# A change to a kernel

A Trainium2 kernel in raw Bass. Each change is traced through the code before it is run; then its result is given, and at the end why.

## The inputs

From the reference program:

~~~python
D_MODEL = 1024
BATCH = 1
SEQ = 1024
DEPTH = 1
DEC_BATCH = 8
DEC_SEQ = 8
PAST_LEN = 4096
PAGE_SIZE = 128
N_HEADS = 8
HEAD_DIM = 64
N_KV_HEADS = 2
GROUP = N_HEADS // N_KV_HEADS
ATTN_DIM = N_HEADS * HEAD_DIM
KV_DIM = N_KV_HEADS * HEAD_DIM
N_IDX_HEADS = 4
IDX_DIM = 64
TOPK_MAX = 256
CONV_DIM = D_MODEL - ATTN_DIM
CONV_WIDTH = 3
MIX_DIM = ATTN_DIM + CONV_DIM
D_FF = 2816
PLE_DIM = 256
ROPE_THETA = 10000.0
RMS_EPS = 1e-6
Q_BLOCK = 128
_SPLITS = (ATTN_DIM, KV_DIM, KV_DIM, N_IDX_HEADS * IDX_DIM, IDX_DIM, N_IDX_HEADS, CONV_DIM, CONV_DIM, CONV_DIM)
PROJ_DIM = ATTN_DIM + 2 * KV_DIM + N_IDX_HEADS * IDX_DIM + IDX_DIM + N_IDX_HEADS + 3 * CONV_DIM
kernel_name = 'hybrid_dsa_shortconv_macaron_step'
_drawn_inputs = setup_inputs
def setup_inputs(seed: int = 0) -> dict:
    key = jax.random.key(seed)
    ks = jax.random.split(key, 32)
    f32 = jnp.float32
    n_pages = PAST_LEN // PAGE_SIZE
    n_pool = (DEC_BATCH * n_pages * 5) // 4
    def nrm(k, shape, scale):
        return jax.random.normal(k, shape, f32) * scale
    def gain(k, shape):
        return 1.0 + 0.05 * jax.random.normal(k, shape, f32)
    page_table = jax.random.permutation(ks[0], n_pool)[:DEC_BATCH * n_pages].reshape(DEC_BATCH, n_pages).astype(jnp.int32)
    return {
        'x_prompt': nrm(ks[1], (BATCH, SEQ, D_MODEL), 1.0),
        'x_sample': nrm(ks[2], (DEC_BATCH, DEC_SEQ, D_MODEL), 1.0),
        'cache_k': nrm(ks[3], (DEPTH, n_pool, PAGE_SIZE, N_KV_HEADS, HEAD_DIM), 1.0),
        'cache_v': nrm(ks[4], (DEPTH, n_pool, PAGE_SIZE, N_KV_HEADS, HEAD_DIM), 1.0),
        'cache_idx_k': nrm(ks[5], (DEPTH, n_pool, PAGE_SIZE, IDX_DIM), 1.0),
        'state_conv': nrm(ks[6], (DEPTH, DEC_BATCH, CONV_WIDTH - 1, CONV_DIM), 1.0),
        'page_table': page_table,
        'p_prompt': nrm(ks[7], (DEPTH, BATCH, SEQ, PLE_DIM), 1.0),
        'p_sample': nrm(ks[8], (DEPTH, DEC_BATCH, DEC_SEQ, PLE_DIM), 1.0),
        'g_ffn1': gain(ks[9], (DEPTH, D_MODEL)),
        'w1_gate': nrm(ks[10], (DEPTH, D_MODEL, D_FF), D_MODEL ** -0.5),
        'w1_up': nrm(ks[11], (DEPTH, D_MODEL, D_FF), D_MODEL ** -0.5),
        'w1_down': nrm(ks[12], (DEPTH, D_FF, D_MODEL), D_FF ** -0.5),
        'g_mix': gain(ks[13], (DEPTH, D_MODEL)),
        'w_in': nrm(ks[14], (DEPTH, D_MODEL, PROJ_DIM), D_MODEL ** -0.5),
        'conv_w': nrm(ks[15], (DEPTH, CONV_WIDTH, CONV_DIM), CONV_WIDTH ** -0.5),
        'w_out': nrm(ks[16], (DEPTH, MIX_DIM, D_MODEL), MIX_DIM ** -0.5),
        'g_ffn2': gain(ks[17], (DEPTH, D_MODEL)),
        'w2_gate': nrm(ks[18], (DEPTH, D_MODEL, D_FF), D_MODEL ** -0.5),
        'w2_up': nrm(ks[19], (DEPTH, D_MODEL, D_FF), D_MODEL ** -0.5),
        'w2_down': nrm(ks[20], (DEPTH, D_FF, D_MODEL), D_FF ** -0.5),
        'g_ple': gain(ks[21], (DEPTH, D_MODEL)),
        'w_ple_gate': nrm(ks[22], (DEPTH, D_MODEL, D_MODEL), D_MODEL ** -0.5),
        'w_ple_proj': nrm(ks[23], (DEPTH, PLE_DIM, D_MODEL), PLE_DIM ** -0.5),
        'g_final': gain(ks[24], (D_MODEL,)),
    }
def setup_inputs(seed=0):
    import zlib
    import numpy as np
    out = dict(_drawn_inputs(seed))
    spreads = {}
    factors = {'g_ffn2': 3.735, 'g_ple': 7.362}
    for name, (base, spread) in spreads.items():
        noise = np.random.default_rng([zlib.crc32(name.encode()), seed]).standard_normal(out[name].shape)
        drawn = base * np.exp(spread * noise) if base else spread * noise
        out[name] = __import__('jax').numpy.asarray(drawn.astype(out[name].dtype))
    for name, factor in factors.items():
        out[name] = (out[name] * factor).astype(out[name].dtype)
    return out
~~~

## The kernel

This version passes the check below. Parts that the changes do not touch are left out, as marked.

~~~python
import numpy as np
import concourse.bass as bass
from concourse import mybir
from contextlib import ExitStack
f32, f32r, bf16, i32 = mybir.dt.float32, mybir.dt.float32r, mybir.dt.bfloat16, mybir.dt.int32
fp16 = mybir.dt.float16
ALU, ACT, AX = mybir.AluOpType, mybir.ActivationFunctionType, mybir.AxisListType
D, FF = 1024, 2816
SEQ, NB, DT = 1024, 8, 8
NS = NB * DT
T = SEQ + NS
KT, FT = D // 128, FF // 128
# ... lines 13 to 17 left out
HALF = PAST // 2
HW = HALF + DT
NEG = -3.0e38
OFF = -float(2 ** 100)
WIDTH = (576, 512)
BASE = (0, 576)
CHUNKS = ((0, 1), (2,))
CH = ((0, 288), (288, 288), (0, 512))
GROUP = (0, 0, 1)
BLOCKS = ((0, 1, 2, 3), (4, 5, 6, 7))
PARTS = (2, 2, 4)
FIRST = (NS, 0, 0)
PPOS = (0, 288 - NS, 576 - NS)
N_IN, N_OUT, N_PLE = 21, 8, 8
T_IK, T_K, T_Q, T_V, T_CONV = 2, 3, 4, 8, 9
RING, PROD = 4, 3
K_RING, V_RING = 3, 8
# ... lines 35 to 39 left out
def group(b):
    return int(b > 3)
def lcol(b):
    return NS + 128 * b if b < 4 else 128 * (b - 4)
# ... lines 44 to 50 left out
def qk_pieces(b):
    return even_pieces(128 * (b + 1), 512)
# ... lines 53 to 56 left out
def weave(main, groups, first=0, last=None):
    near = lambda i: any(e[0] == "d" for e in main[i + 1:i + 3])
    spots = [i for i, e in enumerate(main) if e[0] == "p" and not near(i)][first:last]
    at = {}
# ... lines 61 to 67 left out
class Plan:
    def __init__(self):
        self.products, self.tiles, self.first_use, self.last_use = [], [], {}, {}
# ... lines 71 to 76 left out
    def product(self, kind, w, c, *key):
        pn = len(self.products)
        self.products.append((kind, w, c, key))
        if w is not None:
            self.first_use.setdefault(w, pn)
            self.last_use[w] = pn
        return [("p", pn, j) for j in range(PARTS[c])][-1 if kind == "pj" else 0:]
# ... lines 84 to 124 left out
    def embeds(self, g, rows):
        out = []
        for m in rows:
            w = self.weight("ring", N_IN + N_OUT + m)
            for c in CHUNKS[g]:
                out += self.product("pg", w, c, m) + self.product("pj", None, c, m) + [("sq", 4, c, m)]
        return out
    def norm(self, k, c, apart=False):
        groups = [[("sums", k, c)], [("diag", k, c)], [("spread", k, c)] + [("scale", k, c, m) for m in range(4)], [("scale", k, c, m) for m in range(4, KT)]]
        return groups if apart else [e for g in groups for e in g]
    def prompt(self, blocks):
        units = [(b, r) for b in blocks for r in range(8)]
        groups = []
        for s in range(len(units) + 2):
            now, one, two = [units[i] if 0 <= i < len(units) else None for i in (s, s - 1, s - 2)]
            qk = [("qk", *now, i) for i in range(len(qk_pieces(now[0])))] if now else []
# ... lines 141 to 149 stand in the diff
    def samples(self):
        logits, slot, at = [], {}, {}
        for ch in range(16):
            for i in range(5 if ch % 4 == 3 else 4):
                slot["kq", ch, i] = len(logits)
                logits.append((ch, i))
        piece = lambda k: ("kq", *divmod(k, 4))
        put = lambda s, e: at.setdefault(s, []).append(e)
# ... lines 158 to 179 left out
        groups = [[("kl", k)] for k in range(K_RING)] + [[("ks", 0, 0)]]
# ... lines 181 to 183 left out
    def order(self):
# ... lines 185 to 190 left out
        first = self.two_chunks(0, range(FT))
        ev += first[:1] + [("sums", 0, 1), ("diag", 0, 1)] + first[1:2] + [("spread", 0, 1)] + scales(0, 1, range(KT))
        first = first[2:]
        first = weave(first, [[("ga", i)] for i in range(NB * PAGES // 2)], 1, 140)
        ev += weave(first, squares(0, 2) + [[("sums", 0, 2)]], 20, 120)
        ev += self.down(0, PAIRS - 1, 0, 1)
        last = self.down(0, PAIRS - 1, 1, 1)
        ev += last[:6] + [("sums", 1, 0), ("diag", 1, 0)] + last[6:] + [("spread", 1, 0)] + [("scale", 1, 0, m) for m in range(KT)]
        ev += [("spill", 0), ("rtab", 0), ("il", 0), ("il", 1)]
        first = weave(self.in_proj(0), self.norm(1, 1, True), 0, 2)
        side = [[("iw", 0)], [("prep",)]] + [[("isc", 2, h, 0), ("isc", 2, h + 1, 0)] for h in (0, 2)]
# ... lines 202 to 209 left out
        first = self.one_chunk(0)
        search = [[("st", j)] for j in range(10, 32)] + [[("sties", i)] for i in range(7)]
        groups = self.samples()
# ... lines 213 to 215 left out
        groups = groups[K_RING + 1:]
# ... lines 217 to 220 left out
        for i, e in enumerate((("ties", 2), ("pick", 2), ("ties", 3), ("pick", 3))):
            units[4 + i].append(e)
        first = weave(first, groups + units + [[], [("mix", 0)], [("back", 0)]], 45, -2)
        ev += weave(first, search, 2, 44)
        first = self.out_proj(0)
        ev += first[:3] + self.down(0, PAIRS - 1, 2, 1) + [("spill", 1), ("rtab", 1)]
        ev += weave(first[3:], self.norm(1, 2, True), 0, 6)
        first = weave(self.in_proj(1), [[]] + self.norm(2, 0, True) + self.norm(2, 1, True), 0, 20)
        side = [[("iw", 1)]] + [[("isc", b, h, i) for i in range(len(idx_pieces(b)))] for b in BLOCKS[1] for h in range(4)]
        side += [[("bt", "B1", j)] for j in range(EARLY // 2)] + [[("vtr", 1)]] + [[("bt", "B1", j)] for j in range(EARLY // 2, EARLY)]
        ev += weave(first, side, 26, None)
        first = self.two_chunks(1, range(FT - 2))
# ... lines 233 to 239 stand in the diff
        ev += weave(first, side + [[], [("mix", 1)], [("back", 1)]], 1, -14)
        ev += self.out_proj(1)
        first = self.two_chunks(1, range(FT - 2, FT))
        ev += weave(first, self.norm(2, 2, True), 0, 8) + self.down(1, PAIRS - 1, 0) + self.down(1, PAIRS - 1, 1)
        first = self.one_chunk(1)
        side = squares(3, 0) + self.norm(3, 0, True) + squares(3, 1) + self.norm(3, 1, True) + [[("pe", 0)], [("pe", 1)]]
        ev += weave(first, side, 16, 90)
        first = self.embeds(0, range(4))
        ev += first[:2] + self.down(1, PAIRS - 1, 2, 3) + weave(first[2:], self.norm(3, 2, True), 0, 6)
        ev += self.embeds(1, range(N_PLE))
        first = self.embeds(0, range(4, N_PLE))
        first = weave(first, self.norm(4, 2, True) + [[("y", 2)]], 0, 7)
# ... lines 252 to 255 left out
    def with_weights(self, events):
# ... lines 257 to 264 left out
        def split():
# ... lines 266 to 312 left out
    def n(self, kind, *key):
        return self.count[kind][key]
# ... lines 315 to 362 left out
def program(nc, t_in, t_out, x_spill, idx_flat):
    plan = Plan()
    events, products, n, total = plan.events, plan.products, plan.n, plan.total
# ... lines 366 to 368 left out
    with ctx:
        def at(name, shape, dt, offset):
            return nc.alloc_sbuf_tensor_at(name, shape, dt, offset=16512 + offset)
        def sem(name):
            return ctx.enter_context(nc.semaphore(name))
        XA, XNA, XB, XNB, H, P, FREE = 63488, 81920, 118784, 135168, 167936, 180736, 197120
# ... lines 375 to 403 left out
        tb = [at(f"tb{i}", [128, WIDTH[0]], f32, 47104 + 2304 * i) for i in range(4)]
        rope = [at(f"rope{g}", [128, 2, WIDTH[g]], f32, 56320) for g in range(2)]
        x = [at("xa", [128, KT, WIDTH[0]], f32, XA), at("xb", [128, KT, WIDTH[1]], f32, XB)]
        attn = [at("attn_a", [128, 4, WIDTH[0]], f32, XA), at("attn_b", [128, 4, WIDTH[1]], f32, XB)]
# ... lines 408 to 414 left out
        sq = [at(f"sq{s}", [128, 512], f32, FREE + 2048 * s) for s in range(3)]
        ssq = [at("ssq_a", [128, WIDTH[0]], f32, FREE + 6144), at("ssq_b", [128, WIDTH[1]], f32, FREE + 8448)]
        diag_free, diag_h = at("diag", [128, 4, 128], f32, FREE + 10496), at("diag_h", [128, 4, 128], f32, 60928)
        sel_raw = at("sel_raw", [128, 2, 256], f32, FREE + 12544)
        iqT = [at("iqT_a", [128, 2, WIDTH[0]], f32, H), at("iqT_b", [128, 2, WIDTH[1]], f32, H + 3584)]
# ... lines 420 to 426 stand in the diff
        ik_s = at("ik_s", [128, NS], f32, P + 15360)
        K_hi = [at("K_hi0", [128, 2, 256], f32r, P + 2048), at("K_hi1", [128, 2, 256], f32r, P + 10240)]
        PTs = [at(f"PTs{s}", [128, 2, 128], f32, P + 6144 + 1024 * s) for s in range(2)]
# ... lines 430 to 449 left out
        equal = [at("equal_a", [128, 512], bf16, XNA + 17152), at("equal_b", [128, 1024], bf16, FREE + 13312)]
        ties = [at("ties_a", [128, 512], fp16, XNA + 18176), at("ties_b", [128, 1024], fp16, XNB + 28928)]
        Sx = [[at(f"Sx_a{s}", [128, 512], f32, XNA + 2048 * s) for s in range(2)], [at(f"Sx_b{s}", [128, 1024], f32, XNB + 4096 * s) for s in range(2)]]
# ... lines 453 to 460 stand in the diff
        Sa = [at(f"Sa{s}", [128, 1024 + NS * s], f32, FREE + 4096 * s) for s in range(2)]
        qs_hi, qs_lo, qs_f = [at(name, [128, 4, 192], dt, XNA + o) for name, dt, o in (("qs_hi", f32r, 25088), ("qs_lo", f32r, 28160), ("qs_f", f32, 28160))]
        Oc = at("Oc", [128, 4, 128], f32, XNA + 31232)
        wide = at("wide", [128, 4, 128], f32, XNA + 33280)
        new_f = at("new_f", [128, NB, DT], f32, XNA + 35328)
        mask_new = at("mask_new", [128, NS], bf16, XNA + 35584)
# ... lines 467 to 478 left out
        ps = ctx.enter_context(nc.psum_tensor("ps", [128, 8, 512], f32))
# ... lines 480 to 490 left out
        x_loaded = [[sem(f"x_loaded{c}{j}") for j in range(2)] for c in range(3)]
        loaded, hi_done, lo_done = [sem(f"loaded{s}") for s in range(2)], sem("hi_done"), sem("lo_done")
        prod_done, silu_done, hmul_done, hhi_done, h_ready = sem("prod_done"), sem("silu_done"), sem("hmul_done"), sem("hhi_done"), sem("h_ready")
        down_done, acc_done = sem("down_done"), sem("acc_done")
        sq_done, ssq_done, sums_done, rms_done, recip_done = sem("sq_done"), sem("ssq_done"), sem("sums_done"), sem("rms_done"), sem("recip_done")
        diag_done, spread_done, xnf_done, xn_hi_done = sem("diag_done"), sem("spread_done"), sem("xnf_done"), sem("xn_hi_done")
        xn_pool, xn_dve = sem("xn_pool"), sem("xn_dve")
        idx_gathered, idx_loaded = sem("idx_gathered"), [sem(f"idx_loaded{s}") for s in range(2)]
        x_spilled, rope_loaded = [sem(f"x_spilled{g}") for g in range(2)], [sem(f"rope_loaded{g}") for g in range(2)]
        in_act, in_dve, rope_mul, rope_done = sem("in_act"), sem("in_dve"), sem("rope_mul"), sem("rope_done")
        k_hi_done, k_ready, k_stored, stored = sem("k_hi_done"), sem("k_ready"), sem("k_stored"), sem("stored")
        conv_step, conv_summed, conv_done = sem("conv_step"), sem("conv_summed"), sem("conv_done")
        iw_t, iw_copied, prep_zero, prep_done, wm_t, wm_ready = sem("iw_t"), sem("iw_copied"), sem("prep_zero"), sem("prep_done"), sem("wm_t"), sem("wm_ready")
        idx_mm, idx_relu, idx_acc = sem("idx_mm"), sem("idx_relu"), sem("idx_acc")
        si_mm, si_relu, si_w, si_evac, s0_pad = sem("si_mm"), sem("si_relu"), sem("si_w"), sem("si_evac"), sem("s0_pad")
        v_t, v_copied, masks_ready = sem("v_t"), sem("v_copied"), sem("masks_ready")
        top_step, smask_ready = sem("top_step"), sem("smask_ready")
        s_cand_ready, s_signs_added, b_cand_ready, b_signs_added = sem("s_cand_ready"), sem("s_signs_added"), sem("b_cand_ready"), sem("b_signs_added")
        q_hi_done, q_ready, qs_step, qs_ready = sem("q_hi_done"), sem("q_ready"), sem("qs_step"), sem("qs_ready")
        qk_done, smax_done, max_step, nb_done, exp_done, ri_done, dg_done = sem("qk_done"), sem("smax_done"), sem("max_step"), sem("nb_done"), sem("exp_done"), sem("ri_done"), sem("dg_done")
        tr_done, pt_done, pv_done, inv_done, o_done = sem("tr_done"), sem("pt_done"), sem("pv_done"), sem("inv_done"), sem("o_done")
        kv_loaded = [sem(f"kv_loaded{s}") for s in range(K_RING)]
        K_hi_done, K_ready, s_mm, s_evac, s_step, s_nbias, s_exp = sem("K_hi_done"), sem("K_ready"), sem("s_mm"), sem("s_evac"), sem("s_step"), sem("s_nbias"), sem("s_exp")
        s_tr, s_pt, s_pv, s_ov, s_lowest, s_weight = sem("s_tr"), sem("s_pt"), sem("s_pv"), sem("s_ov"), sem("s_lowest"), sem("s_weight")
        s_diag, s_spread, s_wide, s_o = sem("s_diag"), sem("s_spread"), sem("s_wide"), sem("s_o")
        mix_hi, mixa_ready, mixc_ready = sem("mix_hi"), sem("mixa_ready"), sem("mixc_ready")
        x_back, wo_added = [[sem(f"x_back{g}{j}") for j in range(4)] for g in range(2)], sem("wo_added")
        pe_loaded, pe_hi_done, pe_ready = [sem(f"pe_loaded{g}") for g in range(2)], sem("pe_hi_done"), sem("pe_ready")
        sig_done, pmul_done, ple_done, y_stored = sem("sig_done"), sem("pmul_done"), sem("ple_done"), sem("y_stored")
# ... lines 520 to 535 left out
        def q_rows(u):
            return slice(64 * (u % 2), 64 * (u % 2) + 64), u // 2
# ... lines 538 to 540 left out
        def _(sp):
            dma = sp.dma_start
            def load(l):
                slot, name = plan.items[l]
                if name[0] == "w":
                    tile = plan.tiles[name[1]]
                    src = t_in["w_ring"][tile[1]] if tile[0] == "ring" else t_in[f"w{tile[1] + 1}_gu"][tile[2], tile[3]]
                elif name[0] == "d":
                    src = t_in[f"w{name[1] + 1}_d"][2 * name[3] + name[4]].rearrange("p (k n) -> p k n", k=KT)
                else:
                    src = t_in["w_pp"][name[1]]
# ... lines 552 to 556 left out
            def begin():
# ... lines 558 to 590 left out
            def product(pn, half):
                kind, w, c, key = products[pn]
                if kind != "in" or half < PARTS[c] - 1 or c == 0:
                    return
                t, g = key[0], GROUP[c]
                cols = slice(BASE[g], BASE[g] + WIDTH[g])
                first = FIRST[CHUNKS[g][0]]
                if t == T_IK:
                    sp.wait_ge(rope_done, n("rope", t, c))
                    if g == 0:
                        dma(t_out["ik"][:, 0:NS], ik_s[0:64, :]).then_inc(stored, 16)
                    at_ = 128 * BLOCKS[g][0]
                    dma(t_out["ik"][:, BASE[g] + first:BASE[g] + WIDTH[g]], ikT[0:64, at_:at_ + WIDTH[g] - first]).then_inc(stored, 16)
                elif t == T_K:
                    sp.wait_ge(rope_done, n("rope", t, c))
                    dma(t_out["k"][:, cols], tb[2][:, 0:WIDTH[g]]).then_inc(k_stored, 16)
                elif t == T_V:
                    sp.wait_ge(in_act, n("in_act", pn))
                    dma(t_out["v"][:, cols], vT[g][:, :]).then_inc(stored, 16)
                elif t == N_IN - 1 and g == 1:
                    sp.wait_ge(conv_done, total("conv"))
                    dma(t_out["conv"], conv_new[:, :, :]).then_inc(stored, 16)
# ... lines 613 to 641 left out
            does = {"begin": begin, "ld": next_load, "ga": gather, "il": index_keys, "spill": spill, "rtab": rope_table, "p": product,
# ... lines 643 to 647 left out
            sp.wait_ge(stored, 16 * 6)
            sp.wait_ge(y_stored, 96)
        @block.gpsimd
        def _(pool):
            g_ = nc.gpsimd
            def begin():
                g_.memset(ones[:, :], 1.0)
                g_.memset(eps[:, :], 1e-6).then_inc(memset_done, 1)
                g_.memset(iqbd[:, :, :], 0.0).then_inc(prep_zero, 1)
            def split(l):
                slot, name = plan.items[l]
                pool.wait_ge(hi_done, l + 1)
                g_.tensor_tensor(lo[slot][:, :, :], raw[l % 2][:, :, :], hi[slot][:, :, :].bitcast(f32), ALU.subtract).then_inc(lo_done, 1)
            def scale(k, c, m):
                if k < 4 and m in POOL_LO:
# ... lines 663 to 687 stand in the diff
                g_.memset(qs_f[:, :, :], 0.0).then_inc(qs_step, 1)
                pool.wait_ge(qs_step, 1)
                for gg in range(4):
                    for h in range(2):
                        for b in range(2):
                            src = attn[0][64 * h:64 * h + 64, gg, 0:NS].rearrange("p (q b t) -> p q b t", b=2, t=DT)
                            last = g_.tensor_copy(qs_f[64 * h:64 * h + 64, :, 128 * b + 32 * h + 8 * gg:128 * b + 32 * h + 8 * gg + 8], src[:, :, b, :])
                last.then_inc(qs_step, 1)
                pool.wait_ge(qs_step, 2)
                g_.tensor_copy(qs_hi[:, :, :], qs_f[:, :, :]).then_inc(qs_step, 1)
                pool.wait_ge(qs_step, 3)
                g_.tensor_tensor(qs_lo[:, :, :], qs_f[:, :, :], qs_hi[:, :, :].bitcast(f32), ALU.subtract).then_inc(qs_ready, 1)
            def keys(ch, i):
# ... lines 701 to 703 left out
                g_.tensor_tensor(kv_kr[s][:, :, :], kv_k[s], K_hi[(k - 1) % 2][:, :, :].bitcast(f32), ALU.subtract).then_inc(K_ready, 1)
            def mix(g):
                for j in range(4):
                    pool.wait_ge(mix_hi, 8 * g + 2 * j + 2)
                    g_.tensor_tensor(xn_lo[g][:, 4 + j, :], convf[g][:, j, :], xn_hi[g][:, 4 + j, :].bitcast(f32), ALU.subtract).then_inc(mixc_ready, 1)
            def embed(g):
                for kt in range(2):
# ... lines 711 to 717 stand in the diff
                    does[e[0]](*e[1:])
        @block.scalar
        def _(act):
            A = nc.scalar.activation
            def begin():
                act.dma_start(x[0][:, 4:8, own(0)], t_in["x_in"][:, 4:8, 0:CH[0][1]]).then_inc(x_loaded[0][1], 16)
                act.dma_start(x[0][:, 4:8, own(1)], t_in["x_in"][:, 4:8, CH[1][0]:WIDTH[0]]).then_inc(x_loaded[1][1], 16)
                for dst, src in ((ptab[:, :], "page_table"), (conv_st[:, :, :, :], "conv_state"), (wgt[:, :, :], "wgt_sel"),
                                 (bits[:, :], "bits"), (sel_raw[:, :, :], "sel")):
                    act.dma_start(dst, t_in[src]).then_inc(rest_loaded, 16)
                for j in range(2):
                    act.dma_start(x[1][:, 4 * j:4 * j + 4, :], t_in["x_in"][:, 4 * j:4 * j + 4, BASE[1]:T]).then_inc(x_loaded[2][j], 16)
            def split(l):
# ... lines 731 to 735 left out
                elif name[0] == "d":
# ... lines 737 to 741 left out
                    if pair == 0 and (f, g) in ((0, 1), (1, 0)):
                        side = 0 if f == 0 else 1
# ... lines 744 to 750 left out
            def square(k, c, m):
# ... lines 752 to 764 left out
            def sums(k, c):
# ... lines 766 to 772 left out
            def scale(k, c, m):
# ... lines 774 to 777 left out
            def product(pn, half):
                kind, w, c, key = products[pn]
                if half < PARTS[c] - 1:
                    return
                g, z = GROUP[c], bank(pn, c)
                if kind == "gate":
                    f, j = key
                    u = n("unit", f, j, c)
                    act.wait_ge(prod_done, pn + 1)
                    if j:
                        act.wait_ge(hmul_done, n("unit", f, j - 1, c))
                    A(silu[g][:, own(c)], z, ACT.Silu).then_inc(silu_done, 1)
                elif kind == "up":
                    f, j = key
                    u = n("unit", f, j, c)
                    act.wait_ge(hmul_done, u)
                    A(h_hi[g][h_at(c, j % 2)], z, ACT.Copy).then_inc(hhi_done, 1)
                elif kind == "pg":
                    m, = key
                    act.wait_ge(prod_done, pn + 1)
                    if m:
                        act.wait_ge(ple_done, n("pj", m - 1, c))
                    A(silu[g][:, own(c)], z, ACT.Sigmoid).then_inc(sig_done, 1)
                elif kind == "in":
                    projected(pn, key[0], c, g, z)
            def projected(pn, t, c, g, z):
                o, k = CH[c]
                if t < T_V:
# ... lines 806 to 809 left out
                    if t == T_IK:
                        for q in range(2):
                            A(zt[64 * q:64 * q + 64, own(c)], z[0:64], ACT.Copy)
                        A(iwT[g][64:96, own(c)], z[64:96], ACT.Copy)
                    for q in range(4):
                        src = (32 * (q ^ 1)) % (64 if t == T_IK else 128)
                        last = A(swp[32 * q:32 * q + 32, own(c)], z[src:src + 32], ACT.Copy)
                    last.then_inc(in_act, 1)
                    if t == T_K:
                        first, at_ = FIRST[c], PPOS[c]
# ... lines 820 to 826 stand in the diff
                    A(vT[g][:, own(c)], z, ACT.Copy).then_inc(in_act, 1)
                elif conv_part(t)[1] == 0:
                    act.wait_ge(prod_done, pn + 1)
                    if t == T_CONV:
# ... lines 831 to 833 left out
                    A(tb[0][:, own(c)], z, ACT.Copy).then_inc(in_act, 1)
            def index_logits(b, h, i):
# ... lines 836 to 839 left out
                A(rl[group(b)][:, q % 2, 0:k], ps[:, 3 + q % 2, 0:k], ACT.Relu).then_inc(idx_relu, 1)
# ... lines 841 to 847 left out
            def sample_scores(kc):
                act.wait_ge(si_w, kc + 1)
                if kc == 0:
                    act.wait_ge(xnf_done, n("scale", 1, 1, KT - 1))
                half, o, k = (kc // 4, (kc % 4) * 512, 512) if kc < 8 else (1, HALF, DT)
                A(S0[64 * half:64 * half + 64, o:o + k], ps[64 * half:64 * half + 64, 7, 0:k], ACT.Copy).then_inc(si_evac, 1)
            def sample_signs(j):
                act.wait_ge(s_cand_ready, j + 1)
                A(s_hits[:, COUNTED:HW], S0[:, COUNTED:HW], ACT.Sign, bias=s_cands[:, j:j + 1].bitcast(f32), scale=-1.0,
                  accum_out=s_extra[:, 0:1]).then_inc(s_signs_added, 1)
            def signs(name, j):
                if name != "A":
                    b, q = SEARCH[name][1], 32 * (name == "B2") + j + 1
                    act.wait_ge(b_cand_ready, q)
                    A(hits_of(name, j)[b][:, :], sc(b), ACT.Sign, bias=b_cands[:, j:j + 1].bitcast(f32), scale=-1.0,
                      accum_out=b_extra[:, 0:1]).then_inc(b_signs_added, 1)
            def values(g):
                act.wait_ge(v_t, g + 1)
# ... lines 866 to 880 stand in the diff
                g, s = group(b), r % 2
                u, k = n("pv", b, r), 128 * (b + 1)
                act.wait_ge(nb_done, u)
                A(Sx[g][s][:, 0:k], Sx[g][s][:, 0:k], ACT.Exp, bias=nb[:, s:s + 1], scale=0.125, accum_out=rs[:, s:s + 1]).then_inc(exp_done, 1)
            def transposed(b, r, i):
                g = group(b)
                o, k = page_groups(b)[i]
                if i == 0:
# ... lines 889 to 891 left out
                    A(dg[:, r % 2, :], ident[:, 0, :], ACT.Copy, scale=ri[:, r % 2:r % 2 + 1]).then_inc(dg_done, 1)
                act.wait_ge(tr_done, n("ptr", b, r, i))
                wait(act, pv_done, n("pv", b, r) - 2)
                A(PT[g][r % 2][:, o:o + k, :].rearrange("p a b -> p (a b)"), ps[:, 6, 0:128 * k], ACT.Copy).then_inc(pt_done, 1)
# ... lines 896 to 931 left out
            does = {"begin": begin, "sp": split, "sq": square, "sums": sums, "scale": scale, "p": product, "isc": index_logits, "st": sample_signs, "bt": signs,
# ... lines 933 to 938 left out
        def _(dve):
# ... lines 940 to 945 left out
            def begin():
                dve.wait_ge(consts_loaded, 32)
            def square(k, c, m):
# ... lines 949 to 956 left out
            def sums(k, c):
# ... lines 958 to 960 left out
            def diagonals(k, c):
# ... lines 962 to 967 left out
            def scale(k, c, m):
# ... lines 969 to 976 left out
            def product(pn, half):
                kind, w, c, key = products[pn]
                if half < PARTS[c] - 1:
                    return
                g, z = GROUP[c], bank(pn, c)
                if kind == "up":
                    f, j = key
                    u = n("unit", f, j, c)
                    dve.wait_ge(silu_done, u)
                    dve.wait_ge(prod_done, pn + 1)
                    v.tensor_tensor(z, silu[g][:, own(c)], z, ALU.mult).then_inc(hmul_done, 1)
                    dve.wait_ge(hhi_done, u)
                    v.tensor_tensor(h_lo[g][h_at(c, j % 2)], z, h_hi[g][h_at(c, j % 2)].bitcast(f32), ALU.subtract).then_inc(h_ready, 1)
                elif kind == "out":
                    m, = key
                    dve.wait_ge(x_back[g][m // 2], 16)
                    dve.wait_ge(prod_done, pn + 1)
                    v.tensor_tensor(x[g][:, m, own(c)], z, x[g][:, m, own(c)], ALU.add).then_inc(wo_added, 1)
                elif kind == "pj":
                    m, = key
                    dve.wait_ge(sig_done, n("pg", m, c))
                    dve.wait_ge(prod_done, pn + 1)
                    v.tensor_tensor(z, silu[g][:, own(c)], z, ALU.mult).then_inc(pmul_done, 1)
                    dve.wait_ge(pmul_done, n("pj", m, c))
                    v.tensor_tensor(x[g][:, m, own(c)], z, x[g][:, m, own(c)], ALU.add).then_inc(ple_done, 1)
                elif kind == "in":
                    if key[0] < T_V:
# ... lines 1004 to 1010 stand in the diff
                if t == 0:
                    dve.wait_ge(rope_loaded[g], 16)
                if t == T_K + 2:
                    dve.wait_ge(k_ready, CHUNKS[g][-1] + 1)
# ... lines 1015 to 1023 left out
                if t == T_IK:
                    first, at_ = FIRST[c], PPOS[c]
# ... lines 1026 to 1083 left out
            def prepare():
# ... lines 1085 to 1087 left out
                for h in range(4):
                    for b2 in range(2):
                        src = iqT[0][64 * (h % 2):64 * (h % 2) + 64, h // 2, 0:NS].rearrange("p (pr b t) -> p pr b t", b=2, t=DT)
                        v.tensor_copy(iqbd[64 * b2:64 * b2 + 64, :, 32 * b2 + 8 * h:32 * b2 + 8 * h + 8], src[:, :, b2, :])
                for b2 in range(2):
                    src = ik_s[64 * b2:64 * b2 + 64, :].rearrange("p (pr b t) -> p pr b t", b=2, t=DT)
# ... lines 1094 to 1286 left out
            def logits(b, r, i):
# ... lines 1288 to 1290 left out
                dve.wait_ge(qk_done, q)
                if i == 0 and r >= 2:
                    dve.wait_ge(tr_done, n("ptr", b, r - 2, len(page_groups(b)) - 1))
                elif i == 0 and b - 1 in BLOCKS[g]:
                    dve.wait_ge(tr_done, n("ptr", b - 1, r + 6, len(page_groups(b - 1)) - 1))
                v.tensor_tensor_reduce(out=Sx[g][s][:, o:o + k], in0=ps[:, 5, 0:k], in1=sc(b)[:, o:o + k],
                                       scale=1.0, scalar=NEG, op0=ALU.add, op1=ALU.max, accum_out=mx2[:, s, i:i + 1]).then_inc(smax_done, 1)
                if i + 1 < len(qk_pieces(b)):
                    return
                dve.wait_ge(smax_done, q)
                top = mx2[:, s, 0:1]
                if i:
# ... lines 1303 to 1308 stand in the diff
                s, u = r % 2, n("pv", b, r)
                dve.wait_ge(exp_done, u)
                wait(dve, dg_done, u - 2)
                v.reciprocal(ri[:, s:s + 1], rs[:, s:s + 1]).then_inc(ri_done, 1)
            def attended(b, r):
                if r % 2 == 0:
                    return
                g, q, at_ = group(b), n("o", b, r), lcol(b)
# ... lines 1317 to 1321 left out
                v.tensor_tensor(attn[g][:, r // 2, at_:at_ + 128], ps[:, 7, o:o + 128], inv[g][:, :], ALU.mult).then_inc(o_done, 1)
# ... lines 1323 to 1351 left out
            def sample_out(p):
# ... lines 1353 to 1357 left out
                for b2 in range(2):
                    for h in range(2):
                        rows, cols, tok = slice(64 * h, 64 * h + 64), 64 * b2 + 32 * h, 16 * p + 8 * b2
                        last = v.tensor_copy(attn[0][rows, :, tok:tok + 8], res[rows, cols:cols + 32].rearrange("p (g t) -> p g t", t=DT))
                last.then_inc(s_o, 1)
            def mix(g):
# ... lines 1364 to 1370 stand in the diff
            for e in events:
                if e[0] in does:
                    does[e[0]](*e[1:])
        @block.tensor
        def _(pe):
            mm = nc.tensor.matmul
            transpose = nc.tensor.transpose
            seen, mixed = set(), set()
            def split_mm(out, shi, slo, mhi, mlo, first, last):
                mm(out, shi, mhi, start=first, stop=False)
                mm(out, shi, mlo, start=False, stop=False)
                return mm(out, slo, mhi, start=False, stop=last)
# ... lines 1383 to 1410 left out
            def begin():
                pe.wait_ge(memset_done, 1)
            def product(pn, half):
                kind, w, c, key = products[pn]
                g, out = GROUP[c], bank(pn, c)
                if kind == "pj":
                    bank_free(pn)
                    m, = key
                    pe.wait_ge(pe_ready, g + 1)
                    pe.wait_ge(lo_done, plan.pos["pp", m // 4] + 1)
                    for kt in range(2):
                        i = 2 * (m % 4) + kt
                        last = split_mm(out, hi["d", m // 4][:, i, :], lo["d", m // 4][:, i, :], pe_hi[g][kt][:, own(c)], pe_lo[g][kt][:, own(c)], kt == 0, kt == 1)
                    last.then_inc(prod_done, 1)
                    return
                if half == 0:
                    bank_free(pn)
                    if plan.first_use[w] == pn:
                        pe.wait_ge(lo_done, plan.pos["w", w] + 1)
                k = {"gate": 2 * key[0], "up": 2 * key[0], "in": 1, "out": None, "pg": 3}[kind]
                slot = ("w", w % RING)
                step = KT // PARTS[c]
                for kt in range(step * half, step * half + step):
                    if k is not None:
                        normed(k, c, kt)
                    elif (g, kt) not in mixed:
                        mixed.add((g, kt))
                        pe.wait_ge(*((mixa_ready, 4 * g + kt + 1) if kt < 4 else (mixc_ready, 4 * g + kt - 3)))
                    last = split_mm(out, hi[slot][:, kt, :], lo[slot][:, kt, :], xn_hi[g][:, kt, own(c)], xn_lo[g][:, kt, own(c)], kt == 0, kt == KT - 1)
                if half == PARTS[c] - 1:
                    last.then_inc(prod_done, 1)
# ... lines 1442 to 1457 left out
            def sums(k, c):
# ... lines 1459 to 1480 left out
            def head_weights(g):
# ... lines 1482 to 1485 left out
                cols = [0, lcol(2), lcol(3)] if g == 0 else [lcol(b) for b in BLOCKS[1]]
# ... lines 1487 to 1517 left out
            def sample_scores(kc):
                k = 512 if kc < 8 else DT
                half = kc // 4 if kc < 8 else 1
# ... lines 1521 to 1527 left out
            def values(g):
# ... lines 1529 to 1533 left out
                    pe.wait_ge(iw_copied, 2)
                for j, b in enumerate(BLOCKS[g]):
                    last = transpose(ps[:, 5, 128 * j:128 * j + 128], vT[g][:, lcol(b):lcol(b) + 128], ident[:, 0, :])
                if g == 0:
# ... lines 1538 to 1554 stand in the diff
                if r == 0 and i == 0 and b in (0, 4):
                    if b == 0:
                        pe.wait_ge(s_o, 4)
                    else:
                        pe.wait_ge(xnf_done, n("scale", 2, 1, KT - 1))
# ... lines 1560 to 1578 left out
            def sample_qk(ch, i):
# ... lines 1580 to 1597 left out
                half = cc // 2 if i < 4 else 1
                rows = slice(64 * half, 64 * half + 64)
# ... lines 1600 to 1647 left out
def kernel(**inputs):
# ... lines 1649 to 1653 left out
        both = np.concatenate([sample.reshape(-1, width), prompt.reshape(-1, width)])
# ... lines 1655 to 1659 left out
    cols = list(range(iq0, ik0)) + head(ik0, 0) + list(range(iw0, cb0)) * 16 + list(range(k0, v0))
# ... lines 1661 to 1666 left out
    rows = sum((head(0, g) + head(0, 4 + g) for g in range(4)), []) + list(range(512, 1024))
# ... lines 1668 to 1703 left out
    t_in = {k: nc.dram_tensor("in_" + k, a.shape, mybir.dt.from_np(a.dtype), kind="ExternalInput").ap() for k, a in arrays.items()}
# ... lines 1705 to 1718 left out
~~~

## The check

Each version is built for the chip and then run in the instruction-level simulator with its race detector on. The run must end, and the outputs must be finite and agree with the reference within bounds. A version can fail by a data race, a semaphore race, a deadlock, NaN or inf, wrong values, a read of memory that it has not written, or a refusal by the build. The simulator fills memory that was never written with NaN and refuses most reads of bytes that still belong to an earlier tile. The race detector takes semaphore waits and drains, with what follows from them, as order. Queue order serves between TensorE's matmuls and transposes, except in the row-tile case below; on another engine it does not order a compute instruction's write after an earlier compute instruction's read, whatever the distance. It also counts as data races, when nothing orders them, two engines on one PSUM bank and 32-partition quadrant, reads included; two matmuls from different row tiles of one tiling mode into one bank and quadrant; and two Pool instructions in which different Q7 cores both read or both write the same 16 partitions, the cores being counted from each operand's start partition. A wait on an engine's compute instruction covers its earlier compute instructions. Most reads of SBUF or PSUM bytes last written under another tensor's name are refused, padding included.

## Change 1, to the kernel above

~~~diff
--- before.py
+++ after.py
@@ -141,9 +141,11 @@
             tr = [("ptr", *one, i) for i in range(len(page_groups(one[0])))] if one else []
             pv = [("pv", *two)] if two else []
             if s == 0:
-                groups += [[("qb", now[0])], [], []]
+                groups += [[("qb", now[0], 0), ("qb", now[0], 1)], [("ql", now[0], 0), ("ql", now[0], 1)], []]
             elif now and now[1] == 4 and now[0] + 1 in blocks:
-                groups.append([("qb", now[0] + 1)])
+                groups += [[("qb", now[0] + 1, 0)], [("ql", now[0] + 1, 0)]]
+            elif now and now[1] == 0:
+                groups += [[("qb", now[0], 1)], [("ql", now[0], 1)]]
             for i in range(max(len(qk), len(tr), 1)):
                 groups.append(qk[i:i + 1] + (pv if i == 0 else []) + tr[i:i + 1])
         return groups
@@ -233,7 +235,7 @@
         units = self.prompt(BLOCKS[1])[1:]
         chosen = lambda name: [[("exact", name)], [("room", name)]] + [[(step, b)] for b in SEARCH[name] for step in ("ties", "pick")]
         side = [[("bt", "B1", j)] for j in range(EARLY, 32)] + chosen("B1")
-        side[-4].append(("qb", 4))
+        side[-4] += [("qb", 4, 0), ("qb", 4, 1)]
         late = [[("bt", "B2", j)] for j in range(32)] + chosen("B2")
         for i, g in enumerate(units):
             side.append((late[i] if i < len(late) else []) + g)
@@ -420,7 +422,7 @@
         vT = [at("vT_a", [128, WIDTH[0]], f32, H + 4608), at("vT_b", [128, WIDTH[1]], f32, H + 7680)]
         iwT = [at("iwT_a", [128, WIDTH[0]], f32, H + 4608), at("iwT_b", [128, WIDTH[1]], f32, H + 7680)]
         ikT = at("ikT", [128, SEQ], f32, P)
-        kT_hi, kT_lo = at("kT_hi", [128, SEQ], f32r, P + 4096), at("kT_lo", [128, SEQ], f32r, P + 8192)
+        kT = [at(f"kT{h}", [128, SEQ], f32r, P + 4096 + 4096 * h) for h in range(2)]
         V = at("V", [128, 8, 128], f32, P + 12288)
         vn = at("vn", [NS, 128], f32, P + 14336)
         kn_hi, kn_lo = at("kn_hi", [128, NS], f32r, P + 14848), at("kn_lo", [128, NS], f32r, P + 15104)
@@ -453,8 +455,8 @@
         PT = [[at(f"PT_a{s}", [128, 4, 128], f32, XNA + 4096 + 2048 * s) for s in range(2)],
               [at(f"PT_b{s}", [128, 8, 128], f32, XNB + 8192 + 4096 * s) for s in range(2)]]
         q_at = (XNA + 8192, XNB + 16384)
-        qb_hi = [[at(f"qb_hi{g}{s}", [128, 4, 128], f32r, q_at[g] + 4096 * s) for s in range(2)] for g in range(2)]
-        qb_lo = [[at(f"qb_lo{g}{s}", [128, 4, 128], f32r, q_at[g] + 4096 * s + 2048) for s in range(2)] for g in range(2)]
+        qb_hi = [[at(f"qb_hi{g}{s}", [128, 2, 2, 128], f32r, q_at[g] + 4096 * s) for s in range(2)] for g in range(2)]
+        qb_lo = [[at(f"qb_lo{g}{s}", [128, 2, 2, 128], f32r, q_at[g] + 4096 * s + 2048) for s in range(2)] for g in range(2)]
         inv = [at("inv_a", [128, 128], f32, XNA + 16384), at("inv_b", [128, 128], f32, XNB + 24576)]
         above = at("above", [128, HW], bf16, XNA + 6144)
         cum = at("cum", [128, HW], fp16, XNA + 10272)
@@ -663,25 +665,10 @@
                     g = GROUP[c]
                     pool.wait_ge(xn_hi_done, n("xn_hi", k, c, m))
                     g_.tensor_tensor(xn_lo[g][:, m, own(c)], xnf[g][:, m, own(c)], xn_hi[g][:, m, own(c)].bitcast(f32), ALU.subtract).then_inc(xn_pool, 1)
-            def product(pn, half):
-                kind, w, c, key = products[pn]
-                if kind != "in" or half < PARTS[c] - 1 or key[0] != T_K:
-                    return
-                g, (o, k) = GROUP[c], CH[c]
-                first, at_ = FIRST[c], PPOS[c]
-                pool.wait_ge(k_hi_done, c + 1)
-                z = tb[2]
-                if c == 0:
-                    g_.tensor_tensor(kn_lo[:, :], z[:, 0:NS], kn_hi[:, :].bitcast(f32), ALU.subtract)
-                g_.tensor_tensor(kT_lo[:, at_:at_ + k - first], z[:, o + first:o + k], kT_hi[:, at_:at_ + k - first].bitcast(f32), ALU.subtract).then_inc(k_ready, 1)
             def pad(kc):
                 if kc == 0:
                     pool.wait_ge(xnf_done, n("scale", 1, 1, KT - 1))
                     g_.memset(S0[0:64, HALF:HW], NEG).then_inc(s0_pad, 1)
-            def queries(b):
-                g = group(b)
-                pool.wait_ge(q_hi_done, n("qb", b))
-                g_.tensor_tensor(qb_lo[g][b % 2][:, :, :], attn[g][:, :, lcol(b):lcol(b) + 128], qb_hi[g][b % 2][:, :, :].bitcast(f32), ALU.subtract).then_inc(q_ready, 1)
             def sample_queries():
                 pool.wait_ge(prod_done, last_in[0] + 1)
                 pool.wait_ge(rope_done, n("rope", T_V - 1, 0))
@@ -711,7 +698,7 @@
                     pool.wait_ge(pe_hi_done, 2 * g + kt + 1)
                     last = g_.tensor_tensor(pe_lo[g][kt][:, :], pe_raw[g][kt][:, :], pe_hi[g][kt][:, :].bitcast(f32), ALU.subtract)
                 last.then_inc(pe_ready, 1)
-            does = {"begin": begin, "sp": split, "scale": scale, "p": product, "sil": pad, "qb": queries, "qs": sample_queries,
+            does = {"begin": begin, "sp": split, "scale": scale, "sil": pad, "qs": sample_queries,
                     "ks": keys, "mix": mix, "pe": embed}
             for e in events:
                 if e[0] in does:
@@ -820,7 +807,9 @@
                         act.wait_ge(rope_done, n("rope", t, c))
                         if c == 0:
                             A(kn_hi[:, :], tb[2][:, 0:NS], ACT.Copy)
-                        A(kT_hi[:, at_:at_ + k - first], tb[2][:, o + first:o + k], ACT.Copy).then_inc(k_hi_done, 1)
+                        for h in range(2):
+                            last = A(kT[h][64 * h:64 * h + 64, at_:at_ + k - first], tb[2][64 * h:64 * h + 64, o + first:o + k], ACT.Copy)
+                        last.then_inc(k_hi_done, 1)
                 elif t == T_V:
                     act.wait_ge(prod_done, pn + 1)
                     act.wait_ge(iw_copied, g + 1)
@@ -866,15 +855,19 @@
                 A(V[:, 4 * g:4 * g + 4, :].rearrange("p a b -> p (a b)"), ps[:, 5, :], ACT.Copy).then_inc(v_copied, 1)
                 if g == 0:
                     A(vn[:, :], ps[0:NS, 7, 0:128], ACT.Copy).then_inc(v_copied, 1)
-            def queries(b):
+            def queries(b, half):
                 g = group(b)
                 if b == 0:
                     act.wait_ge(s_pv, total("vp"))
                 act.wait_ge(prod_done, last_in[g] + 1)
                 act.wait_ge(rope_done, n("rope", T_V - 1, CHUNKS[g][-1]))
-                if b - 2 in BLOCKS[g]:
-                    act.wait_ge(qk_done, n("qk", b - 2, 7, len(qk_pieces(b - 2)) - 1))
-                A(qb_hi[g][b % 2][:, :, :], attn[g][:, :, lcol(b):lcol(b) + 128], ACT.Copy).then_inc(q_hi_done, 1)
+                if b - 1 in BLOCKS[g]:
+                    act.wait_ge(qk_done, n("qk", b - 1, 4 * half + 3, len(qk_pieces(b - 1)) - 1))
+                for h in range(2):
+                    src = attn[g][64 * h:64 * h + 64, 2 * half:2 * half + 2, lcol(b):lcol(b) + 128]
+                    for to in range(2):
+                        last = A(qb_hi[g][half][64 * to:64 * to + 64, h, :, :], src, ACT.Copy)
+                last.then_inc(q_hi_done, 1)
             def logits(b, r, i):
                 if i + 1 < len(qk_pieces(b)):
                     return
@@ -1004,7 +997,18 @@
                         rotate(pn, key[0], c, g, z)
                     elif key[0] >= T_CONV:
                         convolve(pn, *conv_part(key[0]), c, g, z)
+            def key_remainders(c):
+                (o, k), first, at_, z = CH[c], FIRST[c], PPOS[c], tb[2]
+                dve.wait_ge(k_hi_done, c + 1)
+                if c == 0:
+                    v.tensor_tensor(kn_lo[:, :], z[:, 0:NS], kn_hi[:, :].bitcast(f32), ALU.subtract)
+                for h in range(2):
+                    own_, other, cols = slice(64 * h, 64 * h + 64), slice(64 - 64 * h, 128 - 64 * h), slice(at_, at_ + k - first)
+                    last = v.tensor_tensor(kT[h][other, cols], z[own_, o + first:o + k], kT[h][own_, cols].bitcast(f32), ALU.subtract)
+                last.then_inc(k_ready, 1)
             def rotate(pn, t, c, g, z):
+                if t == T_K + 1:
+                    key_remainders(c)
                 zt, zs = (tb[0], tb[1]) if t % 2 == 0 else (tb[2], tb[3])
                 cos, sin = rope[g][:, 0, own(c)], rope[g][:, 1, own(c)]
                 o, k = CH[c]
@@ -1303,6 +1307,18 @@
                     step(v.tensor_scalar(mxr[:, s:s + 1], mx2[:, s, 0:1], mx2[:, s, 1:2], None, ALU.max), max_step)
                     top = mxr[:, s:s + 1]
                 v.tensor_scalar(nb[:, s:s + 1], top, -0.125, None, ALU.mult).then_inc(nb_done, 1)
+            def queries(b, half):
+                g = group(b)
+                dve.wait_ge(q_hi_done, n("qb", b, half))
+                if b in (0, 4) and half == 0:
+                    for s in range(2):
+                        for h in range(2):
+                            v.memset(qb_lo[g][s][64 - 64 * h:128 - 64 * h, h, :, :].bitcast(f32), 0.0)
+                for h in range(2):
+                    rows = slice(64 * h, 64 * h + 64)
+                    last = v.tensor_tensor(qb_lo[g][half][rows, h, :, :], attn[g][rows, 2 * half:2 * half + 2, lcol(b):lcol(b) + 128],
+                                           qb_hi[g][half][rows, h, :, :].bitcast(f32), ALU.subtract)
+                last.then_inc(q_ready, 1)
             def inverse(b, r, i):
                 if i:
                     return
@@ -1364,7 +1380,7 @@
                 for j in range(4):
                     dve.wait_ge(mix_hi, 8 * g + 2 * j + 1)
                     v.tensor_tensor(xn_lo[g][:, j, :], attn[g][:, j, :], xn_hi[g][:, j, :].bitcast(f32), ALU.subtract).then_inc(mixa_ready, 1)
-            does = {"begin": begin, "sq": square, "sums": sums, "diag": diagonals, "scale": scale, "p": product, "d": add,
+            does = {"begin": begin, "ql": queries, "sq": square, "sums": sums, "diag": diagonals, "scale": scale, "p": product, "d": add,
                     "iw": head_weights, "prep": prepare, "wm": head_matrix, "isc": index_scores, "bt": threshold_bit,
                     "exact": exact_level, "room": places_left, "ties": number_ties, "pick": choose, "st": sample_bit, "sties": sample_choice, "qk": logits, "ptr": inverse,
                     "pv": attended, "kq": sample_logits, "smax": sample_max, "ov": sample_part, "vw": sample_lowest, "vf": sample_shares, "vo": sample_out, "mix": mix}
@@ -1538,17 +1554,17 @@
                     last = transpose(ps[0:NS, 7, 0:128], vT[0][:, 0:NS], ident[:, 0, :])
                 last.then_inc(v_t, 1)
             def logits(b, r, i):
-                g, (rows, tile) = group(b), q_rows(r)
+                g, half, tile, h = group(b), r // 4, r // 2 % 2, r % 2
                 o, k = qk_pieces(b)[i]
-                if r == 0 and i == 0:
-                    pe.wait_ge(q_ready, n("qb", b))
+                if r % 4 == 0 and i == 0:
+                    pe.wait_ge(q_ready, n("ql", b, half))
                     pe.wait_ge(k_ready, CHUNKS[g][-1] + 1)
                     pe.wait_ge(v_copied, g + 2)
                     if b == 0:
                         pe.wait_ge(s_evac, total("kq"))
                 wait(pe, smax_done, n("qk", b, r, i) - 1)
-                split_mm(ps[:, 5, 0:k], qb_hi[g][b % 2][rows, tile, :], qb_lo[g][b % 2][rows, tile, :],
-                         kT_hi[rows, o:o + k], kT_lo[rows, o:o + k], True, True).then_inc(qk_done, 1)
+                mm(ps[:, 5, 0:k], qb_hi[g][half][:, h, tile, :], kT[h][:, o:o + k], start=True, stop=False)
+                mm(ps[:, 5, 0:k], qb_lo[g][half][:, h, tile, :], kT[h][:, o:o + k], start=False, stop=True).then_inc(qk_done, 1)
             def transposes(b, r, i):
                 g, q = group(b), n("ptr", b, r, i)
                 o, k = page_groups(b)[i]
~~~

### Trace

**1. The hunks in order.**
- Plan: `("qb", b)` becomes `("qb", b, half)` plus a new kind `("ql", b, half)`. The second half of a later block is queued at r = 0 of that block. `side[-4]` gets both qb halves of block 4.
- SBUF: `kT_hi`/`kT_lo` become `kT[0]`, `kT[1]` at the same bytes, P+4096 and P+8192. `qb_hi`/`qb_lo` become `[128, 2, 2, 128]`, still 2048 bytes each, now indexed by half instead of `b % 2`.
- Pool: `product` (key remainders) and `queries` are removed.
- ACT: key copies go to own rows of `kT[h]`; query copies go to both row halves.
- DVE: gains `key_remainders` at t = T_K + 1 and `queries` on "ql".
- PE: `logits` uses two 128-row matmuls in bank 5 in place of three 64-row ones.

**2. Is the arithmetic the same?** ACT puts k_hi of head 0 in rows 0-63 of `kT[0]` and k_hi of head 1 in rows 64-127 of `kT[1]`. DVE writes `kT[h][other, cols]` as `z[own_] - kT[h][own_]`, which is k_lo of head h. ACT writes q_hi of head h at both `to` values. Over 128 rows the first matmul gives q_hi·k_hi + q_hi·k_lo. `qb_lo` holds q_lo on own rows and 0.0 on the others, so the second gives q_lo·k_hi. These are the three products of `split_mm`.

Unit indices: old `q_rows(r)` gives rows 64(r%2), tile r//2. New: r = 0 gives half 0, tile 0, h 0. r = 5 gives half 1, tile 0, h 1, so attn tile 2, rows 64-127. r = 7 gives half 1, tile 1, h 1, so tile 3. All match.

**3. Are all bytes of the operands written?** The memset for h = 0 covers rows 64-127 and for h = 1 rows 0-63, at index h, for s = 0 and 1, in both groups (b 0 and 4). Later blocks write only own rows of `qb_lo`, so the zeros stay. Key columns: c = 0 writes 0..224, c = 1 writes 224..512, c = 2 writes 512..1024. ACT and DVE each cover these for both h, so block 7's reads up to 1024 are covered. Shapes are [64, 2, 128] on source and destination in both the ACT and DVE lines, and [64, 224], [64, 288], [64, 512] for keys.

**4. Are the DVE operands legal?** `key_remainders` reads two SBUF inputs that both start at partition 64h. `queries` likewise. The Trainium skill's Vector engine page warns of two SBUF inputs in different start quadrants; these share one. Only the output starts elsewhere, which that rule does not concern. The memset goes through `.bitcast(f32)` into an f32r tensor under its own name. Whether the build wants the bytes of an f32r matmul operand to come from an f32r output is not stated; the Trainium skill does not say. Zero has the same bits either way.

**5. Key remainders: order.** Group 0 runs t=3 c0, t=3 c1, t=4 c0, t=4 c1, t=5 c0, taking tiles in index order (the body of `in_proj` is left out). ACT increments `k_hi_done` at t=3 after `rope_done`. DVE at t=4 c0 waits for 1, at c1 for 2, in group 1 for 3. ACT never needs a t=4 result from DVE before the t=3 copy, so no cycle arises.

Could tb[2] be overwritten before DVE reads it? At t=4 `zt, zs` are tb[0], tb[1]. At t=5 `if t == T_K + 2: dve.wait_ge(k_ready, CHUNKS[g][-1] + 1)` asks for 2, reached after both remainders; in group 1 it asks for 3. It holds and is reachable, since both increments precede it. `kn_lo` is written before the c = 0 increment, and a wait on a later instruction of the engine covers it.

**6. Do the kT bytes collide with sample buffers?** PTs lie at P+6144..8192, which is columns 512..1023 of `kT[0]`. K_hi1 lies at P+10240..12288, the same columns of `kT[1]`. Group 0 writes only columns 0..511, so the sample phase keeps its bytes. At c = 2 ACT itself now writes over K_hi1, formerly Pool's job. ACT has already passed `act.wait_ge(s_pv, total("vp"))` in `queries(0, 0)`. The last sample PV follows PE's key products, which follow Pool's K_ready, so those readers are behind it. DVE comes after `k_hi_done`.

**7. Query slots: write after read.** Take b = 1, half 0: queued when now = (0, 4). ACT waits `qk_done` for (0, 3, last), the last use of half slot 0. Half 1 of block 1 is queued when now = (1, 0) and waits for (0, 7, last). DVE overwrites `qb_lo` only after `q_hi_done`, hence after the same PE reads. PE at r = 0 and r = 4 waits `q_ready` for its own half; "ql" stands ahead of those qk events. First blocks get both halves before any qk. `prompt(BLOCKS[1])[1:]` drops only the qb pair, which `side[-4]` restores; the ql pair stays as the first unit.

Deadlock? At (1, 0), ACT's wait on qk (0, 7) needs PE, which needs the smax of earlier logits on DVE, all earlier in DVE's list than ql (1, 1). No cycle.

**8. Could the in-place output spoil queries read later?** Half 1 of block b reads attn tiles 2 and 3. `attended` writes tile 2 at r = 5, after pv (b, 5), after qk (b, 5), after `q_ready` for half 1, after ACT and DVE read. Tiles 0 and 1, written at r = 1 and 3, are outside that read. Other blocks have other columns.

**9. Bytes now used sooner.** `qb_hi[0][1]` at XNA+12288..14336 is written at block 0's start rather than at its r = 4. `cum` spans XNA+10272..14384, but serves the sample choice, which feeds the sample softmax and so precedes total s_pv. `equal_a` (17152) and `ties_a` (18176), used by ties and picks 2 and 3, are clear. In group 1, XNB+20480..22528 lay in the normed inputs of chunk 2; ACT's wait on `last_in[1]` covers PE. `equal_b` and `ties_b` (XNB+28928) are clear. The place of the `hits` buffers is left out.

**10. PSUM and PE.** Bank 5 is guarded as before by `smax_done` for the previous piece. The new pair uses start on the first and accumulates on the second over the same columns. Both span all rows, so no row tiles differ. qb_hi's 128 columns give 128 output partitions, with k at most 512.

**11. Plan counts.** `n` reads `self.count[kind][key]`; how it is filled for "ql" is left out. Each qb and ql event yields exactly one increment. Nine more groups enter block group 0's weave; its spacing body is left out. The indices `units[4 + i]` still precede qk of blocks 2 and 3.

**12. Weighing.** No printed line leads to a failure. The riskiest new access is DVE reading tb[2] one tile later than its producer, closed by the `k_ready` wait at T_K + 2. Next is the reuse of the half slots, closed by the `qk_done` wait on r = 4·half + 3. What remains is the f32 memset into an f32r operand and the unseen scratch buffers. The forecast is a pass.

Verdict before the run: it passes the check (chance of passing: 77 in 100).

### Result

The version passed the check. It also gave the right result on a Trainium2 chip.

## Why change 1 passed

A near version failed with a data race:

~~~text
RaceCondition: Serialization hazard (Pool instruction with Q7 core 4 writing SBUF partitions 64-79 then Pool instruction with Q7 core 0 writing SBUF partitions 64-79): the earlier instruction is Pool instruction #260 and engine Pool is only synchronized with Pool instructions through #258 when the current instruction issues; two Q7 cores both reading, or both writing, the same 16 SBUF partitions at the same time can corrupt data and hang the Pool engine (seen on trn2 hardware). Make the Pool engine wait for the earlier instruction's completion before it issues the current one.
Earlier instruction:
[cut]
~~~

From that version to this one (the hunks that bear on the fault; 5 others are left out):

~~~diff
--- before.py
+++ after.py
@@ -670,18 +670,4 @@
                     pool.wait_ge(xnf_done, n("scale", 1, 1, KT - 1))
                     g_.memset(S0[0:64, HALF:HW], NEG).then_inc(s0_pad, 1)
-            def queries(b, half):
-                g = group(b)
-                q = attn[g][:, 2 * half:2 * half + 2, lcol(b):lcol(b) + 128]
-                if b in (0, 4) and half == 0:
-                    pool.wait_ge(q_hi_done, n("qb", b, 0))
-                    for s in range(2):
-                        for h in range(2):
-                            last = g_.memset(qb_lo[g][s][64 - 64 * h:128 - 64 * h, h, :, :].bitcast(f32), 0.0)
-                    last.then_inc(q_zeros, 1)
-                pool.wait_ge(q_hi_done, n("qb", b, half))
-                for h in range(2):
-                    rows = slice(64 * h, 64 * h + 64)
-                    last = g_.tensor_tensor(qb_lo[g][half][rows, h, :, :], q[rows], qb_hi[g][half][rows, h, :, :].bitcast(f32), ALU.subtract)
-                last.then_inc(q_ready, 1)
             def sample_queries():
                 pool.wait_ge(prod_done, last_in[0] + 1)
@@ -1322,4 +1308,16 @@
                     top = mxr[:, s:s + 1]
                 v.tensor_scalar(nb[:, s:s + 1], top, -0.125, None, ALU.mult).then_inc(nb_done, 1)
+            def queries(b, half):
+                g = group(b)
+                dve.wait_ge(q_hi_done, n("qb", b, half))
+                if b in (0, 4) and half == 0:
+                    for s in range(2):
+                        for h in range(2):
+                            v.memset(qb_lo[g][s][64 - 64 * h:128 - 64 * h, h, :, :].bitcast(f32), 0.0)
+                for h in range(2):
+                    rows = slice(64 * h, 64 * h + 64)
+                    last = v.tensor_tensor(qb_lo[g][half][rows, h, :, :], attn[g][rows, 2 * half:2 * half + 2, lcol(b):lcol(b) + 128],
+                                           qb_hi[g][half][rows, h, :, :].bitcast(f32), ALU.subtract)
+                last.then_inc(q_ready, 1)
             def inverse(b, r, i):
                 if i:
~~~

The narrow `qb_lo` writes could break most easily. Per head they cover `rows = slice(64 * h, 64 * h + 64)`, so half of them start at partition 64. The near version issued them on Pool, and the message shows core 4, then core 0, writing partitions 64-79. Counted from the start partition, core 4 reaches 64-79 only in an instruction that starts at 0 and spans more than 64 rows, such as `split`'s `lo` subtract. Core 0 reaches them in one that starts at 64, likely `g_.memset(qb_lo[g][s][64 - 64 * h:128 - 64 * h, h, :, :].bitcast(f32), 0.0)` with h = 0. The message does not name the pair.

Pool's `q_hi_done` waits are on ACT and did not cover #260. The message says Pool was synchronized only through #258.

The passing version has `v.memset(...)` and `v.tensor_tensor(...)` on DVE, which has no Q7 cores. Before the change, Pool's query subtract spanned all 128 partitions from start 0, so each core kept its own rows. The rule comes from the message and the check's text. Pool's remaining narrow copies in `sample_queries` follow `pool.wait_ge(qs_step, 1)`, which covers the full-height memset and Pool's earlier work.

The trace in hindsight. The forecast was right. Steps 2, 3, 5 and 7 carried it: the three products, full coverage of the operands, the late remainder read and the half-slot reuse. 

The reasons are incomplete. Step 1 listed the Pool removals, but no step asked what 64-row operands starting at partition 64 would do on Pool, which is what the near version got wrong.

The result settles step 4's doubt about the f32 memset into an f32r operand, since this version builds and is right on the chip. Steps 9 and 11 rested partly on left-out lines: the `hits` buffers, how `n` counts "ql", and the weave spacing. The pass shows no fault there.

To carry over. When a full-height elementwise operation is cut into half-height ones, check which engine issues them: on Pool, an operand starting at partition 64 next to one starting at 0 and spanning 128 rows puts different Q7 cores on the same partitions unless Pool waits for the earlier instruction's completion.
